# A change to a kernel

A Trainium2 kernel in Tile. Each change is traced through the code before it is run; then its result is given, and at the end why.

## The inputs

From the reference program:

~~~python
D_MODEL = 2048
BATCH = 1
SEQ = 256
DEPTH = 1
FOX_HEADS = 8
FOX_HEAD_DIM = 128
FOX_WIDTH = FOX_HEADS * FOX_HEAD_DIM
NSA_HEADS = 8
NSA_KV_GROUPS = 2
NSA_HPG = NSA_HEADS // NSA_KV_GROUPS
NSA_QK_DIM = 192
NSA_V_DIM = 128
NSA_WIDTH = NSA_HEADS * NSA_V_DIM
CMP_BLOCK = 32
CMP_STRIDE = 16
CMP_HIDDEN = 256
SEL_BLOCK = 64
SEL_TOPK = 16
SEL_LOCAL = 2
FORCE_SCORE = 1.0e4
WINDOW = 512
Q_BLOCK = 128
SEL_Q_CHUNK = 32
KV_K = NSA_KV_GROUPS * NSA_QK_DIM
KV_V = NSA_KV_GROUPS * NSA_V_DIM
D_FF = -(-(8 * D_MODEL) // (3 * 256)) * 256
RMS_EPS = 1e-6
IN_SPLITS = (FOX_WIDTH, FOX_WIDTH, FOX_WIDTH, FOX_HEADS,
             NSA_HEADS * NSA_QK_DIM, KV_K, KV_V, KV_K, KV_V, KV_K, KV_V,
             3 * NSA_HEADS, D_MODEL, D_MODEL)
D_IN = sum(IN_SPLITS)
kernel_name = "hybrid_fox_nsa_gated_parallel_block"
_drawn_inputs = setup_inputs
def setup_inputs(seed: int = 0) -> dict:
    key = jax.random.key(seed)
    ks = jax.random.split(key, 24)
    f32 = jnp.float32
    L = DEPTH
    def nrm(k, shape, fan_in):
        return jax.random.normal(k, shape, f32) * fan_in ** -0.5
    def gain(k, shape):
        return 1.0 + 0.02 * jax.random.normal(k, shape, f32)
    return {
        "x": jax.random.normal(ks[0], (BATCH, SEQ, D_MODEL), f32),
        "norm_attn": gain(ks[1], (L, D_MODEL)),
        "w_in": nrm(ks[2], (L, D_MODEL, D_IN), D_MODEL),
        "fox_f_bias": 3.0 + 0.1 * jax.random.normal(ks[3], (L, FOX_HEADS), f32),
        "fox_q_gain": gain(ks[4], (L, FOX_HEAD_DIM)),
        "fox_k_gain": gain(ks[5], (L, FOX_HEAD_DIM)),
        "nsa_q_gain": gain(ks[6], (L, NSA_QK_DIM)),
        "nsa_kc_gain": gain(ks[7], (L, NSA_QK_DIM)),
        "nsa_ks_gain": gain(ks[8], (L, NSA_QK_DIM)),
        "nsa_kw_gain": gain(ks[9], (L, NSA_QK_DIM)),
        "cmp_pe_k": 0.02 * jax.random.normal(ks[10], (L, CMP_BLOCK, NSA_QK_DIM), f32),
        "cmp_w1_k": nrm(ks[11], (L, CMP_BLOCK * NSA_QK_DIM, CMP_HIDDEN), CMP_BLOCK * NSA_QK_DIM),
        "cmp_w2_k": nrm(ks[12], (L, CMP_HIDDEN, NSA_QK_DIM), CMP_HIDDEN),
        "cmp_pe_v": 0.02 * jax.random.normal(ks[13], (L, CMP_BLOCK, NSA_V_DIM), f32),
        "cmp_w1_v": nrm(ks[14], (L, CMP_BLOCK * NSA_V_DIM, CMP_HIDDEN), CMP_BLOCK * NSA_V_DIM),
        "cmp_w2_v": nrm(ks[15], (L, CMP_HIDDEN, NSA_V_DIM), CMP_HIDDEN),
        "w_up_fox": nrm(ks[16], (L, FOX_WIDTH, D_MODEL), FOX_WIDTH),
        "w_up_nsa": nrm(ks[17], (L, NSA_WIDTH, D_MODEL), NSA_WIDTH),
        "w_out": nrm(ks[18], (L, D_MODEL, D_MODEL), D_MODEL),
        "norm_ffn": gain(ks[19], (L, D_MODEL)),
        "w_ffn_gate": nrm(ks[20], (L, D_MODEL, D_FF), D_MODEL),
        "w_ffn_up": nrm(ks[21], (L, D_MODEL, D_FF), D_MODEL),
        "w_ffn_down": nrm(ks[22], (L, D_FF, D_MODEL), D_FF),
    }
def setup_inputs(seed=0):
    import zlib
    import numpy as np
    out = dict(_drawn_inputs(seed))
    spreads = {}
    factors = {'norm_attn': 6.419,
     'fox_f_bias': 4.567,
     'fox_q_gain': 8.0,
     'fox_k_gain': 8.0,
     'nsa_q_gain': 8.0,
     'nsa_kc_gain': 8.0,
     'nsa_ks_gain': 8.0,
     'nsa_kw_gain': 8.0,
     'cmp_pe_k': 8.0,
     'cmp_pe_v': 43.274,
     'norm_ffn': 4.047}
    for name, (base, spread) in spreads.items():
        noise = np.random.default_rng([zlib.crc32(name.encode()), seed]).standard_normal(out[name].shape)
        drawn = base * np.exp(spread * noise) if base else spread * noise
        out[name] = __import__('jax').numpy.asarray(drawn.astype(out[name].dtype))
    for name, factor in factors.items():
        out[name] = (out[name] * factor).astype(out[name].dtype)
    return out
~~~

## The kernel

This version passes the check below. Parts that the changes do not touch are left out, as marked.

~~~python
from contextlib import ExitStack
import concourse.bass as bass
import concourse.tile as tile
from concourse import mybir
from concourse.masks import make_identity
from concourse._compat import with_exitstack
F32 = mybir.dt.float32
F32R = mybir.dt.float32r
AF = mybir.ActivationFunctionType
ALU = mybir.AluOpType
AX = mybir.AxisListType
P = 128
D = 2048
KB = D // P
T = 256
NT = T // P
DFF = 5632
EPS = 1e-6
NEG = -1.0e30
FH, FD = 8, 128
NH, DK, DV = 8, 192, 128
NCB, STRIDE, CBLK, CHID = 15, 16, 32, 256
# ... lines 23 to 25 left out
RAW_BUFS, SPLIT_BUFS = 5, 4
LOAD_AHEAD, SPLIT_AHEAD = 8, 3
class Chunk:
    hold = False
    def __init__(self, src, nkb, n, mm, pre=None, done=None, need=None):
# ... lines 31 to 36 stand in the diff
    def step(self):
        try:
            self.wait = next(self.gen) or 1
        except StopIteration:
            self.over = True
@with_exitstack
def hybrid_block(ctx: ExitStack, tc: tile.TileContext, x, norm_attn, w_in, fox_f_bias,
# ... lines 44 to 55 left out
    keep = ctx.enter_context(tc.tile_pool(name="keep", bufs=1))
    left = ctx.enter_context(ExitStack())
    ypool = ctx.enter_context(tc.tile_pool(name="ypool", bufs=4, side="right"))
# ... lines 59 to 61 left out
    wpool = right.enter_context(tc.tile_pool(name="wpool", bufs=1, side="right"))
    const = left.enter_context(tc.tile_pool(name="const", bufs=1))
    work = left.enter_context(tc.tile_pool(name="work", bufs=1))
# ... lines 65 to 71 left out
    def u8(pool, shape, dt=F32):
        return pool.tile(shape, dt, tag="u8", name=nm("u8"), bufs=4)
    def wk(shape, tag, bufs, dt=F32):
        pool = keep if tag in ("qs", "sm") else work
        return pool.tile(shape, dt, tag=tag, name=nm(tag), bufs=bufs)
# ... lines 77 to 83 left out
    vec = work.tile([46, P], F32, tag="pt", name="vec", bufs=2)
# ... lines 85 to 87 left out
    fbias = const.tile([P, FH], F32, name="fbias")
    def load_vectors():
# ... lines 90 to 93 left out
        for j, g in enumerate((nsa_q_gain, nsa_kc_gain, nsa_ks_gain, nsa_kw_gain)):
            nc.sync.dma_start(vec[34 + j:35 + j, :], row(g[0:P]))
            for o in (0, DK - P):
                nc.sync.dma_start(vec[38 + j:39 + j, o:o + DK - P], row(g[P:DK]))
        nc.sync.dma_start(pek, cmp_pe_k.rearrange("(j i) d -> j (i d)", i=2))
        nc.sync.dma_start(pev, cmp_pe_v)
        nc.sync.dma_start(fbias, fox_f_bias.partition_broadcast(P))
    vna = work.tile([16, P], F32, tag="pt", name="vna", bufs=2)
# ... lines 102 to 106 left out
    def spawn(gen):
        tk = Task(gen)
        tasks.append(tk)
        return tk
    def finish(tk):
        while not tk.over:
# ... lines 113 to 127 stand in the diff
        eng = nc.scalar if ch is stream[0] else nc.sync
        eng.dma_start(ch.raw[:, :ch.nkb * ch.n].rearrange("p (k n) -> p k n", k=ch.nkb),
                      ch.src.rearrange("(k p) n -> p k n", p=P))
        if ch is stream[0]:
            warm = wk([P, 16], "sm", 11)
            nc.scalar.activation(warm[:, 0:1], ident[:, 0:1], AF.Exp)
    def split(ch):
        m = ch.nkb * ch.n
        hi = wpool.tile([P, 1024], F32R, tag="hi", name=nm("hi"), bufs=SPLIT_BUFS)
# ... lines 137 to 142 stand in the diff
        accs = []
        res = []
        kb1 = 0
        for w in sizes or [2] * (nkb // 2):
            kb0, kb1 = kb1, kb1 + w
            first, last = kb0 == 0, kb1 == nkb
            def pre(first=first):
                if first:
                    accs.extend(bank("acc") for _ in range(NT))
            def mm(ch, kb0=kb0, w=w, first=first, last=last):
                def one(t, j):
# ... lines 154 to 156 left out
                    nc.tensor.matmul(o, h, ch.hi[:, j], start=first and j == 0, stop=False)
                    nc.tensor.matmul(o, h, ch.lo[:, j], start=False, stop=False)
                    nc.tensor.matmul(o, l, ch.hi[:, j], start=False, stop=last and j == w - 1)
# ... lines 160 to 169 left out
            res.append(Chunk(src[kb0 * P:kb1 * P, c0:c0 + n], w, n, mm, pre, fin, nd))
        return res
    vecT = keep.tile([P, 46 + 48 + 32], F32, name="vecT")
    VA, VF, VQ, VK, VNA, VNB, VPK, VPV = 0, 16, 32, 33, 34, 38, 46, 94
    base = const.tile([P, 542], F32, name="base")
    maskF = const.tile([P, 384], F32, name="maskF")
    cvalid = const.tile([P, NH], F32, name="cvalid")
# ... lines 177 to 180 left out
    rx = keep.tile([P, NT], F32, name="rx")
    rh = keep.tile([P, NT], F32, name="rh")
    def constants():
        for o, n, b, st_ in ((0, P, 0, 1), (P, T, -P, 1), (384, P, 0, 1), (512, NCB, CBLK - 1, STRIDE),
                             (527, NCB, CBLK - 1 - P, STRIDE)):
# ... lines 186 to 190 left out
        nc.gpsimd.memset(maskF, 0.0)
        for o, t, n in ((0, 0, P), (P, 1, T)):
            d = maskF[:, o:o + n]
            nc.gpsimd.affine_select(out=d, in_=d, pattern=[[-1, n]], compare_op=ALU.is_ge, fill=NEG,
                                    base=t * P, channel_multiplier=1)
        nc.gpsimd.memset(cvalid, 1.0)
        nc.gpsimd.affine_select(out=cvalid, in_=cvalid, pattern=[[0, NH]], compare_op=ALU.is_ge, fill=0.0,
                                base=-(CBLK - 1), channel_multiplier=1)
        nc.gpsimd.memset(tri, 1.0)
        nc.gpsimd.affine_select(out=tri[:, 0:P], in_=tri[:, 0:P], pattern=[[1, P]],
                                compare_op=ALU.is_ge, fill=0.0, base=0, channel_multiplier=-1)
    tp = bank("tp")
    for _ in range(9):
# ... lines 204 to 217 stand in the diff
        for k in ks:
            b = bank("tp")[:, :T]
            c = q * 512 + k * P
            for t in range(NT):
# ... lines 222 to 228 stand in the diff
            b = bank("tp")
            for j in range(4):
                nc.tensor.transpose(b[:, j * P:(j + 1) * P], srcs[t][:, j * P:(j + 1) * P], ident)
# ... lines 232 to 243 stand in the diff
        nc.scalar.activation(junk[:, :src.shape[-1]], src, AF.Square, accum_out=dst)
    xT = [u8(xpool, [P, 2, 4, T], F32R) for _ in range(4)]
    def x_norm():
        yield 3
        ss = wk([P, 16], "sm", 11)
        for q in range(4):
            for t in range(NT):
                xs = xin[t][:, q * 512:(q + 1) * 512]
                if t:
# ... lines 253 to 270 stand in the diff
        ss = wk([P, 16], "sm", 11)
        for t in range(NT):
            for j in range(nh):
                junk = wk([P, 512], "qs", 4)
                nc.scalar.activation(junk[:, :dk], accs[t][:, c0 + j * dk:c0 + (j + 1) * dk], AF.Square,
                                     scale=rx[:, t:t + 1], accum_out=ss[:, t * nh + j:t * nh + j + 1])
        yield 1
        r = wk([P, 16], "sm", 11)
        rstd_from(r[:, :n], ss[:, :n], dk)
        yield 1
        cf = wk([P, 16], "sm", 11)
# ... lines 282 to 294 stand in the diff
        yield 2
        return qs
    def fox_qk(accs, dst, h0, scale, gcol):
        qs = yield from head_norm(accs, 0, 4, FD, scale)
        for t in range(NT):
            b = bank("tp")
            for j in range(4):
                nc.tensor.transpose(b[:, j * P:(j + 1) * P], qs[t][:, j * P:(j + 1) * P], ident)
            nc.scalar.activation(dst[:, h0:h0 + 4, t * P:(t + 1) * P], b.rearrange("p (h c) -> p h c", h=4),
                                 AF.Copy, scale=vecT[:, gcol:gcol + 1])
            yield 1
    def nsa_heads_T(qs, nh):
        b = bank("tp")
        for j in range(nh):
# ... lines 309 to 311 left out
        b3 = b.rearrange("p (h c) -> p h c", h=4)
        return b3[:, 0:nh], b3[:, 2:2 + nh]
    def put_q(h0, a, b, t):
        da, db = (st[k][:, h0:h0 + 2, t * P:(t + 1) * P] for k in ("nqa", "nqb"))
# ... lines 316 to 330 stand in the diff
        for t in range(NT):
            store(t, *nsa_heads_T(qs[t], nh))
            yield 1
    def put(eng, dst, src, t):
# ... lines 335 to 347 stand in the diff
        for g in range(2):
            fill(kbl[64:P, g, 0:528], 64)
            yield 2
        fill(vcg.rearrange("p a g d -> p (a g d)"))
        for k in pcT:
            yield 2
            fill(k.rearrange("p a t -> p (a t)"))
    spawn(zeros())
    KS, KW = (P, 0), (272, 272 + P)
    vsw = const.tile([P, NT, 2, 2, DV], F32, name="vsw")
# ... lines 358 to 365 stand in the diff
            g3 = accs[t][:, 0:384].rearrange("p (g d) -> p g d", g=2)
            ext = tok[:, t, 640:896].rearrange("p (g d) -> p g d", g=2)
            put("v", ext[:, :, 0:64], g3[:, :, P:DK], t)
            put("v", ext[:, :, 64:P], g3[:, :, 0:64], t)
        st["xa", 0] = spawn(build_xa_k())
    def kv2(accs):
# ... lines 372 to 374 left out
        spawn(nsa_qk(accs, P, 2, 1.0, lambda t, a, b: put_k(2, slice(0, 2), KS[t], P, a, b)))
        st["xa", 1] = spawn(build_xa_v())
    def kv3(accs):
        for t in range(NT):
            put("v", vsw[:, t, 0].rearrange("p g d -> p (g d)"), accs[t][:, 0:256], t)
        v_split(0)
        spawn(nsa_qk(accs, 256, 1, 1.0, lambda t, a, b: put_k(3, slice(0, 1), KW[t], P, a, b)))
    def kv4(accs):
        for t in range(NT):
            put("v", vsw[:, t, 1].rearrange("p g d -> p (g d)"), accs[t][:, DK:DK + 256], t)
        st["gate"] = spawn(nsa_gates([accs[t][:, DK + 256:DK + 280] for t in range(NT)]))
        v_split(1)
        spawn(nsa_qk(accs, 0, 1, 1.0, lambda t, a, b: put_k(3, slice(1, 2), KW[t], P, a, b)))
    gsw = const.tile([P, NH, 6], F32, name="gsw")
    def nsa_gates(srcs):
        e = wk([P, NT, 24], "sg", 2)
        for t in range(NT):
# ... lines 392 to 406 stand in the diff
        b = bank("tp")
        for g in range(2):
            for t in range(NT):
                c = (g * DK, 640 + g * P, g * DK + 64, 384 + g * P)[y]
                nc.tensor.transpose(b[:, (g * 2 + t) * P:(g * 2 + t + 1) * P], tok[:, t, c:c + P], ident)
        nc.scalar.activation(tT[:, y].rearrange("p g t -> p (g t)"), b, AF.Copy)
    def build_xa_k():
# ... lines 414 to 419 left out
        for a in range(2):
            raw = wk([P, 8, 3, 30], "p3", 2)
            for g in range(2):
# ... lines 423 to 439 stand in the diff
        xt = u8(ypool, [P, 32, 60], F32R)
        for a in range(2):
            raw = wk([P, 16, 30], "p3", 2)
# ... lines 443 to 453 stand in the diff
    def cmp_chunks():
        res = []
        for which, w1, nkb in ((0, cmp_w1_k, 48), (1, cmp_w1_v, 32)):
            for kb0 in range(0, nkb, 4):
                def mm(ch, which=which, kb0=kb0):
                    xt = st["xa_t"][2] if which else st["xa_t"][kb0 // 24]
                    o = bank("O")[:60, :CHID]
                    for j in range(4):
                        s = xt[:, kb0 + j if which else (kb0 + j) % 24]
# ... lines 463 to 471 stand in the diff
                                 lambda which=which: [st["xa", which]]))
        return res
    vcg = const.tile([P, 2, 2, DV], F32R, name="vcg")
    pcT = [const.tile([P, 2, T], F32R, name=f"pcT{i}") for i in range(2)]
    def cmp_finish(which):
        yield 1
        b = bank("tp")
        for c in range(2):
            nc.tensor.transpose(b[:, c * 60:(c + 1) * 60], cacc[:, which, c * P:(c + 1) * P], ident[:60, :60])
# ... lines 481 to 494 stand in the diff
        nc.gpsimd.dma_start(wt[:, :, :nd], w2.rearrange("(c p) n -> p c n", p=P))
        yield 2
        if which:
            b = bank("tp")
            for g in range(2):
                for c in range(2):
                    nc.tensor.matmul(b[:15, g * DV:(g + 1) * DV], hid[:, c, g * 15:(g + 1) * 15],
# ... lines 502 to 521 stand in the diff
        nc.tensor.transpose(b[:, 32:62], kn[:30, P:2 * P], ident[:30, :30])
        put_k(1, slice(0, 2), 256, 15, *(b[:, o:o + 30].rearrange("p (g n) -> p g n", g=2) for o in (0, 32)))
    cq = const.tile([P, NT, FH], F32, name="cq")
# ... lines 525 to 554 stand in the diff
        nc.tensor.matmul(b[:FH, P:T], lf[:, 1], tri[:, 0:P], start=False, stop=True)
        nc.tensor.matmul(b[:, 256:264], tri[:, 0:P], lf[:, 0], start=True, stop=True)
# ... lines 557 to 564 stand in the diff
        yield 2
        st["cbc"] = u8(mpool, [P, FH, T])
        nc.gpsimd.dma_start(st["cbc"], cd.partition_broadcast(P))
    def softmax_parts(parts, coef):
        n = len(parts)
# ... lines 570 to 588 stand in the diff
        pb, pt = {}, {}
        for s in range(FH + 2):
            h = s - 2
            if h >= 0:
                o = bank("O")
                nc.tensor.matmul(o[:, 0:T], v[:, 0, h * FD:(h + 1) * FD], pt[h][:, 0:T], start=True, stop=False)
                nc.tensor.matmul(o[:, P:T], v[:, 1, h * FD:(h + 1) * FD], pt[h][:, T:384], start=False, stop=True)
                put_oT(oT, h, o)
            h = s - 1
            if 0 <= h < FH:
                b = bank("tp")
# ... lines 600 to 612 stand in the diff
                nc.tensor.matmul(sc[:, P:384], qT[:, h, P:T], kT[:, h, 0:T], start=True, stop=True)
                pb[h] = wk([P, 768], "p3", 2)
                softmax_parts([(sc[:, P:384], bf[:, P:384], pb[h][:, P:384]),
                               (sc[:, 0:P], bf[:, 0:P], pb[h][:, 0:P])], None)
            yield 3
    def nsa_attention():
        qa, qb = st["nqa"], st["nqb"]
        oT = st["oTn"] = [u8(mpool, [P, NH, T], F32R) for _ in range(2)]
        pb, pt, qsp = {}, {}, {}
# ... lines 622 to 628 stand in the diff
            h = s - 2
            if h >= 0:
                g = h // 4
                o = bank("O")
                ph, pl, p1 = pt.pop(h)
                pc = pcT[h % 2]
                for j, (vh, vl, a, b) in enumerate(((vhl[:, 0, 0, g], vhl[:, 1, 0, g], ph[:, 0:T], pl[:, 0:T]),
                                                    (vhl[:, 0, 1, g], vhl[:, 1, 1, g], ph[:, T:512], pl[:, T:512]),
                                                    (vcg[:, 0, g], vcg[:, 1, g], pc[:, 0], pc[:, 1]))):
# ... lines 638 to 640 left out
                nc.tensor.matmul(o[:, P:T], vsw[:, 1, 0, g], p1[:, 0:P], start=False, stop=False)
                nc.tensor.matmul(o[:, P:T], vsw[:, 1, 1, g], p1[:, P:T], start=False, stop=True)
# ... lines 643 to 645 left out
            if 0 <= h < NH:
                ph, pl = (wk([P, 512], "pt", 2, F32R) for _ in range(2))
                p1 = wk([P, T], "qs", 4)
                pt[h] = ph, pl, p1
                b = bank("tp")
                for j, c in enumerate((512, P, 640, 256)):
                    nc.tensor.transpose(b[:, j * P:(j + 1) * P], pb[h][:, c:c + P], ident)
                b2 = bank("tp")
                for j, c in enumerate((0, 384)):
                    nc.tensor.transpose(b2[:, j * P:(j + 1) * P], pb[h][:, c:c + P], ident)
                for t in range(NT):
# ... lines 657 to 667 stand in the diff
                g = h // 4
                bf = wk([P, 542], "bias", 1)
                nc.scalar.activation(bf, base, AF.Copy, scale=slope[h])
# ... lines 671 to 686 left out
                softmax_parts([(sc[0][:, 0:256], bf[:, 0:256], p[:, 0:256]),
                               (sc[1][:, 0:256], bf[:, P:384], p[:, 256:512]),
                               (sc[2][:, 0:P], bf[:, 384:512], p[:, 512:640]),
                               (sc[2][:, 144:272], bf[:, 384:512], p[:, 640:768]),
                               (sc[2][:, P:143], bf[:, 512:527], p[:, 768:783]),
                               (sc[0][:, 256:271], bf[:, 527:542], p[:, 784:799])], gsw[:, h])
            yield 1 if s else 3
    def fox_evac(key, gcol, h0, scale):
        def done(accs):
            if key not in st:
                st[key] = u8(mpool, [P, FH, T])
            st.setdefault("qk", []).append(spawn(fox_qk(accs, st[key], h0, scale, gcol)))
# ... lines 699 to 706 left out
    def nq_evac(h0, c0):
        def done(accs):
# ... lines 709 to 711 left out
            if c0:
                st["decay"] = spawn(fox_decay([accs[t][:, 0:8] for t in range(NT)]))
            st.setdefault("nq", []).append(spawn(nsa_qk(
                accs, c0, 2, DK ** -0.5, lambda t, a, b: put_q(h0, a, b, t))))
# ... lines 716 to 728 left out
    mid += proj(OFF_FL, 8 + 2 * DK, nq_evac(0, 8))
    mid += proj(OFF_FK + 512, 512, fox_evac("fkT", VK, 4, 1.0))
    tail = proj(OFF_VS, 448, kv3) + proj(OFF_KW + DK, 472, kv4)
    for i in range(1, 4):
        tail += proj(OFF_NQ + 384 * i, 384, nq_evac(2 * i, 0))
    def start_fox(fv_done):
        def done(accs):
            fv_done(accs)
            for tk in st["qk"] + [st["decay"]]:
                finish(tk)
            st["fox"] = spawn(fox_attention())
# ... lines 740 to 743 left out
    for i, ch in enumerate(mid):
# ... lines 745 to 749 left out
    ga = []
    def ga_evac(i):
        def done(accs):
            if i == 0:
                for tk in st["nq"] + [st["gate"], st["cmp", 0], st["cmp", 1], st["fox"]]:
                    finish(tk)
                ga.extend(u8(mpool, [P, D]) for _ in range(NT))
                st["nsa"] = spawn(nsa_attention())
            for t in range(NT):
                put("av"[t], ga[t][:, i * 512:(i + 1) * 512], accs[t], t)
            if i == 3:
                for t in range(NT):
                    nc.scalar.activation(ga[t], ga[t], AF.Sigmoid)
        return done
    for i in range(4):
        stream += proj(OFF_GA + 512 * i, 512, ga_evac(i))
    def up_a_evac(i):
# ... lines 767 to 773 stand in the diff
    for i in range(4):
        stream += gemm(w_up_fox, i * 512, 512, 8, stat_o("oTf"), up_a_evac(i))
    mT = [None] * 8
    mtask, msrc = {}, {}
    SW = (0, 2, 4)
    def gb_evac(i):
        def done(accs):
            st["gb"] = []
            for t in range(NT):
                g = wk([P, 512], "qs", 4)
                nc.scalar.activation(g, accs[t], AF.Sigmoid, scale=rx[:, t:t + 1])
# ... lines 785 to 791 left out
                yield 1
    def up_b_evac(i):
        def done(accs):
# ... lines 795 to 802 stand in the diff
        return done
    for i in range(4):
        stream += proj(OFF_GB + 512 * i, 512, gb_evac(i))
# ... lines 806 to 808 left out
    def open2():
        left.close()
        pools[2] = left.enter_context(tc.tile_pool(name="pool2", bufs=1, reuse_waits="tile"))
# ... lines 812 to 814 left out
    def p2(shape, tag, bufs, dt=F32):
        return pools[2].tile(shape, dt, tag=tag, name=nm(tag), bufs=bufs)
    def p3(shape, tag, bufs, dt=F32):
        return pools[3].tile(shape, dt, tag=tag, name=nm(tag), bufs=bufs)
# ... lines 819 to 832 left out
    def put_plain(dst, b, gains):
        if gains is None:
            d0, d1 = (dst[:, o].rearrange("p k t -> p (k t)") for o in range(2))
            nc.scalar.activation(d0, b, AF.Copy)
            nc.vector.tensor_tensor(d1, b, d0.bitcast(F32), op=ALU.subtract)
            return
        src = [b[:, k * T:(k + 1) * T] for k in range(2)]
        for k in range(2):
            nc.scalar.activation(dst[:, 0, k], src[k], AF.Copy, scale=gains[k])
        for k in range(2):
            nc.vector.scalar_tensor_tensor(dst[:, 1, k], src[k], gains[k], dst[:, 0, k].bitcast(F32),
                                           op0=ALU.mult, op1=ALU.subtract)
    def put_seven(dst, b, gains):
        d0, d1 = (dst[:, o].rearrange("p o t -> p (o t)") for o in range(2))
# ... lines 847 to 849 left out
        else:
            for k in range(2):
                nc.scalar.activation(a[:, k * T:(k + 1) * T], b[:, k * T:(k + 1) * T], AF.Copy, scale=gains[k])
# ... lines 853 to 855 left out
        nc.vector.tensor_tensor(fo[:, 1], bo[:, 1], bo[:, 0], op=ALU.subtract)
        nc.vector.tensor_tensor(fo[:, 0], bo[:, 3], bo[:, 0], op=ALU.subtract)
        nc.vector.scalar_tensor_tensor(fo[:, 2], fo[:, 0], -1.0, bo[:, 1], op0=ALU.mult, op1=ALU.subtract)
        nc.vector.tensor_tensor(fo[:, 3], bo[:, 2], fo[:, 2], op=ALU.add)
# ... lines 860 to 865 left out
    def transpose_pair(make, srcs, c, kp, sevens, gains=None, where="tp"):
# ... lines 867 to 872 left out
        dst = make(kp)
# ... lines 874 to 877 left out
    class Pair:
        def __init__(self, unit, kp, seven, srcs, mm, pre=None, mid=None, done=None, need=None):
            self.unit, self.kp, self.seven, self.srcs, self.mm = unit, kp, seven, srcs, mm
            self.pre, self.mid, self.done, self.need = pre, mid, done, need
            self.parts = 2 if seven else 1
            self.hold = False
            self.raw = None
            self.op = []
# ... lines 886 to 891 left out
        def split(self, n):
            mk = (p2, p2, p3, p3)[n % PARTS]
            hi, lo = (mk([P, 4, 512], k, 2, F32R) for k in ("hi8", "lo8"))
            src, m = self.raw, 4
            if self.seven:
                if not self.op:
# ... lines 898 to 903 left out
                    src, m = w[:, 1:4], 3
                else:
                    src = self.sums
# ... lines 907 to 913 left out
    def unit(order, sevens, srcs, act, done, need, hooks=None, add=None):
# ... lines 915 to 928 left out
        def mm_seven(ch):
            a = act(ch.kp)
            o0 = a.shape[2] - 7
            for key in ("m1 m2 m3 m5 m7 m6 m4" if seen else "m1 m5 m7 m6 m2 m4 m3").split():
                o, part, slot_ = {"m1": (0, 0, 0), "m2": (1, 0, 1), "m3": (6, 0, 2), "m4": (2, 1, 3),
                                  "m5": (3, 1, 0), "m6": (5, 1, 2), "m7": (4, 1, 1)}[key]
                hi, lo = ch.op[part]
                mac(key, a[:, 0, o0 + o], a[:, 1, o0 + o], hi[:, slot_], lo[:, slot_])
        def mm_plain(ch):
            a = act(ch.kp)
            hi, lo = ch.op[0]
            for c in range(2):
                if c and ch.mid:
                    ch.mid()
                for t in range(NT):
                    for k in range(2):
                        sl = ((1, 2), (0, 3))[c][k]
                        if a.shape[2] == 8:
                            ah, al = (a[:, o, ((1, 2), (0, 3))[t][k]] for o in range(2))
                        else:
                            ah, al = (a[:, o, k, t * P:(t + 1) * P] for o in range(2))
# ... lines 950 to 970 left out
        for j, kp in enumerate(order):
# ... lines 972 to 977 left out
            pre, mid = hooks.get((j, 0)), hooks.get((j, 1))
# ... lines 979 to 982 left out
    def add_rows(src, c0):
        def add(c):
# ... lines 985 to 989 left out
    hs = {}
# ... lines 991 to 1008 left out
    def h_rms():
        s2 = wk([P, 16], "sm", 11)
# ... lines 1011 to 1018 left out
    hid = {}
# ... lines 1020 to 1025 left out
        hid[f, a] = transpose_pair(lambda kp: home(g, kp, sevens), hsrc[f], a * 256, (f - f0) * 2 + a, sevens,
                                   where="acc")
# ... lines 1028 to 1051 left out
    def down_unit(g, i, order, hooks):
        f0, f1 = GROUPS[g]
        done, add = down(g, i)
# ... lines 1055 to 1130 left out
    for i, ch in enumerate(stream):
        if i < ffn:
            run_att(i, ch)
        if i >= ffn and ch.pre:
            ch.pre()
        if i + 8 >= ffn:
            run_ffn(i)
        if ch.need:
            for tk in ch.need():
                finish(tk)
        if i < ffn and ch.pre:
            ch.pre()
# ... lines 1143 to 1145 left out
            transpose_gain(xT[q], xin, q, VA, ks)
        if ch.done:
            ch.done()
        while late:
# ... lines 1150 to 1163 stand in the diff
_OUTS = [((1, 256, 2048), "float32")]
def kernel(**inputs):
    import numpy as _np
    import concourse.bacc as _bacc
# ... lines 1168 to 1172 left out
    for name in _INS:
        a = _np.ascontiguousarray(inputs[name])
        arrays[f"in_{name}_dram"] = a
        args.append(nc.dram_tensor(f"in_{name}_dram", a.shape, _mybir.dt.from_np(a.dtype), kind="ExternalInput").ap())
    for i, (shape, dtype) in enumerate(_OUTS):
        dt = _mybir.dt.from_np(_np.dtype(dtype))
        args.append(nc.dram_tensor(f"out_{i}_dram", shape, dt, kind="ExternalOutput").ap())
# ... lines 1180 to 1184 left out
~~~

## The check

Each version is built for the chip and then run in the instruction-level simulator with its race detector on. The run must end, and the outputs must be finite and agree with the reference within bounds. A version can fail by a data race, a semaphore race, a deadlock, NaN or inf, wrong values, a read of memory that it has not written, or a refusal by the build. The simulator fills memory that was never written with NaN and refuses most reads of bytes that still belong to an earlier tile. Tile gives a tile its slot at its first write; tiles of one tag take their slots in the order in which the code first writes them, while other ready work may be reordered; a deadlock over slots is found when the kernel is built. The race detector takes semaphore waits and drains, with what follows from them, as order. Queue order serves between TensorE's matmuls and transposes, except in the row-tile case below; on another engine it does not order a compute instruction's write after an earlier compute instruction's read, whatever the distance. It also counts as data races, when nothing orders them, two engines on one PSUM bank and 32-partition quadrant, reads included; two matmuls from different row tiles of one tiling mode into one bank and quadrant; and two Pool instructions in which different Q7 cores both read or both write the same 16 partitions, the cores being counted from each operand's start partition. A wait on an engine's compute instruction covers its earlier compute instructions. Most reads of SBUF or PSUM bytes last written under another tensor's name are refused, padding included.

## Change 1, to the kernel above

~~~diff
--- before.py
+++ after.py
@@ -31,6 +31,17 @@
         self.src, self.nkb, self.n, self.mm = src, nkb, n, mm
         self.pre, self.done, self.need = pre, done, need
         self.raw = self.hi = self.lo = None
+class Metered:
+    def __init__(self, eng):
+        self.eng, self.n = eng, 0
+    def __getattr__(self, name):
+        def issue(*a, **k):
+            m = 1
+            for d in (k["out"] if "out" in k else a[0]).shape[1:]:
+                m *= d
+            self.n += m + 64
+            return getattr(self.eng, name)(*a, **k)
+        return issue
 class Task:
     def __init__(self, gen):
         self.gen, self.wait, self.over = gen, 0, False
@@ -113,15 +124,19 @@
             tk.step()
         if tk in tasks:
             tasks.remove(tk)
-    def slot():
-        left = 2
+    ve = Metered(nc.vector)
+    room = [0, 0]
+    def gain_room(n):
+        room[0] = min(room[0] + n - (ve.n - room[1]), 3000)
+        room[1] = ve.n
+    def slot(every=False):
         for tk in list(tasks):
             if tk.over:
                 continue
             tk.wait -= 1
-            if tk.wait <= 0 and left:
+            if tk.wait <= 0 and (every or room[0] > 0):
                 tk.step()
-                left -= 1
+                gain_room(0)
         tasks[:] = [tk for tk in tasks if not tk.over]
     def load(ch):
         ch.raw = wpool.tile([P, 1024], F32, tag="raw", name=nm("raw"), bufs=RAW_BUFS)
@@ -137,6 +152,7 @@
         lo = wpool.tile([P, 1024], F32R, tag="lo", name=nm("lo"), bufs=SPLIT_BUFS)
         nc.scalar.activation(hi[:, :m], ch.raw[:, :m], AF.Copy)
         nc.vector.tensor_tensor(lo[:, :m], ch.raw[:, :m], hi[:, :m].bitcast(F32), op=ALU.subtract)
+        ve.n += m + 64
         ch.hi = hi[:, :m].rearrange("p (k n) -> p k n", k=ch.nkb)
         ch.lo = lo[:, :m].rearrange("p (k n) -> p k n", k=ch.nkb)
     def gemm(src, c0, n, nkb, stat, done, need=None, sizes=None):
@@ -204,14 +220,14 @@
         nc.tensor.matmul(tp[:, 0:P], ident, ident, start=True, stop=True)
     tp = bank("tp")
     nc.tensor.transpose(tp[:, 0:16], vna, ident[:16, :16])
-    nc.vector.tensor_copy(vecT[:, 0:16], tp[:, 0:16])
+    ve.tensor_copy(vecT[:, 0:16], tp[:, 0:16])
     def vectors():
         tp = bank("tp")
         nc.tensor.transpose(tp[:, 0:46], vec[0:46, :], ident[:46, :46])
         for y in range(3):
             nc.tensor.transpose(tp[:, VPK + 16 * y:VPK + 16 * y + 16], pek[:, y * P:(y + 1) * P], ident[:16, :16])
         nc.tensor.transpose(tp[:, VPV:VPV + 32], pev, ident[:32, :32])
-        nc.vector.tensor_copy(vecT[:, 16:126], tp[:, 16:126])
+        ve.tensor_copy(vecT[:, 16:126], tp[:, 16:126])
     def stat_of(tiles):
         return lambda kb, t, part: tiles[kb // 4][:, part, kb % 4, t * P:(t + 1) * P]
     def transpose_gain(dst, srcs, q, gcol, ks=range(4)):
@@ -222,7 +238,7 @@
                 nc.tensor.transpose(b[:, t * P:(t + 1) * P], srcs[t][:, c:c + P], ident)
             g = vecT[:, gcol + q * 4 + k:gcol + q * 4 + k + 1]
             nc.scalar.activation(dst[:, 0, k], b, AF.Copy, scale=g)
-            nc.vector.scalar_tensor_tensor(dst[:, 1, k], b, g, dst[:, 0, k].bitcast(F32),
+            ve.scalar_tensor_tensor(dst[:, 1, k], b, g, dst[:, 0, k].bitcast(F32),
                                            op0=ALU.mult, op1=ALU.subtract)
     def transpose_plain(dst, srcs):
         for t in range(NT):
@@ -232,12 +248,12 @@
             b3 = b.rearrange("p (k c) -> p k c", k=4)
             hi = dst[:, 0, :, t * P:(t + 1) * P]
             nc.scalar.activation(hi, b3, AF.Copy)
-            nc.vector.tensor_tensor(dst[:, 1, :, t * P:(t + 1) * P], b3, hi.bitcast(F32), op=ALU.subtract)
+            ve.tensor_tensor(dst[:, 1, :, t * P:(t + 1) * P], b3, hi.bitcast(F32), op=ALU.subtract)
             yield 1
     def rstd_from(dst, ssq, n):
         w = ssq.shape[-1]
         v = wk([P, 16], "sm", 11)
-        nc.vector.tensor_scalar(v[:, :w], ssq, 1.0 / n, EPS, op0=ALU.mult, op1=ALU.add)
+        ve.tensor_scalar(v[:, :w], ssq, 1.0 / n, EPS, op0=ALU.mult, op1=ALU.add)
         nc.gpsimd.tensor_tensor(dst, v[:, :w], nhalf[:, :w], op=ALU.pow)
     def row_ssq(dst, src):
         junk = wk([P, 512], "qs", 4)
@@ -253,18 +269,18 @@
                     row_ssq(ss[:, 4 + q:5 + q], xs)
                 else:
                     junk = wk([P, 512], "qs", 4)
-                    nc.vector.tensor_tensor_reduce(out=junk, in0=xs, in1=xs, scale=1.0, scalar=0.0, op0=ALU.mult,
+                    ve.tensor_tensor_reduce(out=junk, in0=xs, in1=xs, scale=1.0, scalar=0.0, op0=ALU.mult,
                                                    op1=ALU.add, accum_out=ss[:, q:q + 1])
             if q < 3:
                 yield 3
         s2 = wk([P, 16], "sm", 11)
-        nc.vector.tensor_reduce(s2[:, :NT], ss[:, :8].rearrange("p (t q) -> p t q", t=NT), axis=AX.X, op=ALU.add)
+        ve.tensor_reduce(s2[:, :NT], ss[:, :8].rearrange("p (t q) -> p t q", t=NT), axis=AX.X, op=ALU.add)
         rstd_from(rx, s2[:, :NT], D)
         yield 3
         vectors()
         yield 3
         constants()
-    spawn(x_norm())
+    xn = spawn(x_norm())
     st = {"xa_t": [None] * 3}
     def head_norm(accs, c0, nh, dk, scale):
         n = NT * nh
@@ -282,13 +298,13 @@
         qs = []
         for t in range(NT):
             sl = slice(t * nh, (t + 1) * nh)
-            nc.vector.tensor_scalar(cf[:, sl], r[:, sl], rx[:, t:t + 1], float(scale), op0=ALU.mult, op1=ALU.mult)
+            ve.tensor_scalar(cf[:, sl], r[:, sl], rx[:, t:t + 1], float(scale), op0=ALU.mult, op1=ALU.mult)
             q = wk([P, 512], "qs", 4)
             src = accs[t][:, c0:c0 + nh * dk].rearrange("p (h d) -> p h d", h=nh)
             q3 = q.rearrange("p (h d) -> p h d", d=P if dk == P else 2 * P)[:, :nh]
-            nc.vector.tensor_tensor(q3[:, :, 0:dk], src, cf[:, sl].unsqueeze(2).to_broadcast([P, nh, dk]), op=ALU.mult)
+            ve.tensor_tensor(q3[:, :, 0:dk], src, cf[:, sl].unsqueeze(2).to_broadcast([P, nh, dk]), op=ALU.mult)
             if dk > P:
-                nc.vector.tensor_tensor(q3[:, :, dk:2 * P], src[:, :, P:dk],
+                ve.tensor_tensor(q3[:, :, dk:2 * P], src[:, :, P:dk],
                                         cf[:, sl].unsqueeze(2).to_broadcast([P, nh, dk - P]), op=ALU.mult)
             qs.append(q)
             yield 1
@@ -316,15 +332,15 @@
         g = vecT[:, VNB:VNB + 1]
         nc.scalar.activation(da, a, AF.Copy, scale=vecT[:, VNA:VNA + 1])
         nc.scalar.activation(db, b, AF.Copy, scale=g)
-        nc.vector.scalar_tensor_tensor(db[64:P], b[64:P], g[64:P], db[64:P].bitcast(F32),
+        ve.scalar_tensor_tensor(db[64:P], b[64:P], g[64:P], db[64:P].bitcast(F32),
                                        op0=ALU.mult, op1=ALU.subtract)
     def put_k(gi, groups, c, n, a, b):
         ga_, gb_ = vecT[:, VNA + gi:VNA + gi + 1], vecT[:, VNB + gi:VNB + gi + 1]
         ah, al, bh, bl = (k[:, groups, c:c + n] for k in (kah, kal, kbh, kbl[0:64]))
         nc.scalar.activation(ah, a, AF.Copy, scale=ga_)
         nc.scalar.activation(bh, b, AF.Copy, scale=gb_)
-        nc.vector.scalar_tensor_tensor(al, a, ga_, ah.bitcast(F32), op0=ALU.mult, op1=ALU.subtract)
-        nc.vector.scalar_tensor_tensor(bl, b[0:64], gb_[0:64], bh[0:64].bitcast(F32),
+        ve.scalar_tensor_tensor(al, a, ga_, ah.bitcast(F32), op0=ALU.mult, op1=ALU.subtract)
+        ve.scalar_tensor_tensor(bl, b[0:64], gb_[0:64], bh[0:64].bitcast(F32),
                                        op0=ALU.mult, op1=ALU.subtract)
     def nsa_qk(accs, c0, nh, scale, store):
         qs = yield from head_norm(accs, c0, nh, DK, scale)
@@ -335,13 +351,13 @@
         if eng == "a":
             nc.scalar.activation(dst, src, AF.Copy, scale=rx[:, t:t + 1])
         else:
-            nc.vector.tensor_scalar(dst, src, rx[:, t:t + 1], None, op0=ALU.mult)
+            ve.tensor_scalar(dst, src, rx[:, t:t + 1], None, op0=ALU.mult)
     kah, kal, kbh, kbl = (const.tile([P, 2, 528], F32R, name=n) for n in ("kah", "kal", "kbh", "kbl"))
     zcol = const.tile([P, 1], F32, name="zcol")
-    nc.vector.memset(zcol, 0.0)
+    ve.memset(zcol, 0.0)
     def zeros():
         def fill(dst, p0=0):
-            nc.vector.tensor_copy(dst, zcol[p0:P].to_broadcast([P - p0, dst.shape[-1]]))
+            ve.tensor_copy(dst, zcol[p0:P].to_broadcast([P - p0, dst.shape[-1]]))
         yield 8
         for k in (kah, kal, kbh, kbl):
             fill(k[:, :, 271])
@@ -358,8 +374,9 @@
     vhl = const.tile([P, 2, 2, 2, DV], F32R, name="vhl")
     def v_split(j):
         nc.scalar.activation(vhl[:, 0, j], vsw[:, 0, j], AF.Copy)
-        nc.vector.tensor_tensor(vhl[:, 1, j], vsw[:, 0, j], vhl[:, 0, j].bitcast(F32), op=ALU.subtract)
+        ve.tensor_tensor(vhl[:, 1, j], vsw[:, 0, j], vhl[:, 0, j].bitcast(F32), op=ALU.subtract)
     def kv1(accs):
+        finish(xn)
         tok = st["tok"] = u8(mpool, [P, NT, 1024])
         for t in range(NT):
             put("a", tok[:, t, 0:512], accs[t], t)
@@ -392,15 +409,15 @@
             put("v", e[:, t], srcs[t], t)
         nc.scalar.activation(e, e, AF.Exp, scale=-1.0)
         yield 5
-        nc.vector.tensor_scalar(e, e, 1.0, None, op0=ALU.add)
+        ve.tensor_scalar(e, e, 1.0, None, op0=ALU.add)
         g = wk([P, NT, 24], "sg", 2)
-        nc.vector.reciprocal(g, e)
+        ve.reciprocal(g, e)
         yield 1
         g4 = g.rearrange("p t (h c) -> p t h c", c=3)
         for j, (t, c) in enumerate(((1, 1), (1, 2), (0, 1), (0, 2))):
-            nc.vector.tensor_copy(gsw[:, :, j], g4[:, t, :, c])
-        nc.vector.tensor_tensor(gsw[:, :, 4], g4[:, 0, :, 0], cvalid, op=ALU.mult)
-        nc.vector.tensor_copy(gsw[:, :, 5], g4[:, 1, :, 0])
+            ve.tensor_copy(gsw[:, :, j], g4[:, t, :, c])
+        ve.tensor_tensor(gsw[:, :, 4], g4[:, 0, :, 0], cvalid, op=ALU.mult)
+        ve.tensor_copy(gsw[:, :, 5], g4[:, 1, :, 0])
         yield 1
     def tok_transpose(y):
         tok, tT = st["tok"], st["tT"]
@@ -423,17 +440,17 @@
                 for y, lo, hi, par in ((0, 0, P, 0), (1, 0, 64, 0), (1, 64, P, 1), (2, 0, P, 1)):
                     src = tT[lo:hi, y, g].rearrange("p (n j i) -> p j n i", j=8, i=2)[:, :, a:a + 15, par]
                     pe = vecT[lo:hi, VPK + 16 * y + 8 * a:VPK + 16 * y + 8 * a + 8]
-                    nc.vector.tensor_tensor(raw[lo:hi, :, y, g * 15:(g + 1) * 15], src,
+                    ve.tensor_tensor(raw[lo:hi, :, y, g * 15:(g + 1) * 15], src,
                                             pe.unsqueeze(2).to_broadcast([hi - lo, 8, 15]), op=ALU.add)
             yield 1
             xt = u8(ypool, [P, 24, 60], F32R)
             r2 = raw.rearrange("p j y n -> p (j y) n")
             nc.scalar.activation(xt[:, :, 0:30], r2, AF.Copy)
-            nc.vector.tensor_tensor(xt[:, :, 30:60], r2, xt[:, :, 0:30].bitcast(F32), op=ALU.subtract)
+            ve.tensor_tensor(xt[:, :, 30:60], r2, xt[:, :, 0:30].bitcast(F32), op=ALU.subtract)
             xa[a] = xt
             yield 1
     def build_xa_v():
-        yield 9
+        yield 4
         tT = st["tT"]
         tok_transpose(3)
         yield 1
@@ -443,11 +460,11 @@
             for g in range(2):
                 src = tT[:, 3, g].rearrange("p (n i) -> p i n", i=16)[:, :, a:a + 15]
                 pe = vecT[:, VPV + 16 * a:VPV + 16 * a + 16]
-                nc.vector.tensor_tensor(raw[:, :, g * 15:(g + 1) * 15], src,
+                ve.tensor_tensor(raw[:, :, g * 15:(g + 1) * 15], src,
                                         pe.unsqueeze(2).to_broadcast([P, 16, 15]), op=ALU.add)
             sl = slice(16 * a, 16 * a + 16)
             nc.scalar.activation(xt[:, sl, 0:30], raw, AF.Copy)
-            nc.vector.tensor_tensor(xt[:, sl, 30:60], raw, xt[:, sl, 0:30].bitcast(F32), op=ALU.subtract)
+            ve.tensor_tensor(xt[:, sl, 30:60], raw, xt[:, sl, 0:30].bitcast(F32), op=ALU.subtract)
             yield 1
         st["xa_t"][2] = xt
     cacc = wk([60, 2, CHID], "pt", 2)
@@ -463,9 +480,9 @@
                         nc.tensor.matmul(o, s, ch.hi[:, j], start=j == 0, stop=False)
                         nc.tensor.matmul(o, s, ch.lo[:, j], start=False, stop=j == 3)
                     if kb0 == 0:
-                        nc.vector.tensor_copy(cacc[:, which], o)
+                        ve.tensor_copy(cacc[:, which], o)
                     else:
-                        nc.vector.tensor_tensor(cacc[:, which], o, cacc[:, which], op=ALU.add)
+                        ve.tensor_tensor(cacc[:, which], o, cacc[:, which], op=ALU.add)
                 last = kb0 + 4 == nkb
                 fin = (lambda which=which: st.__setitem__(("cmp", which), spawn(cmp_finish(which)))) if last else None
                 res.append(Chunk(w1[kb0 * P:(kb0 + 4) * P, :], 4, CHID, mm, None, fin,
@@ -481,14 +498,14 @@
         hs = wk([P, 2, 60], "qs", 4)
         nc.scalar.activation(hs.rearrange("p c n -> p (c n)"), b[:, 0:120], AF.Copy)
         pre = wk([P, 2, 30], "cs", 4)
-        nc.vector.tensor_tensor(pre, hs[:, :, 0:30], hs[:, :, 30:60], op=ALU.add)
+        ve.tensor_tensor(pre, hs[:, :, 0:30], hs[:, :, 30:60], op=ALU.add)
         e = wk([P, 2, 30], "cs", 4)
         nc.scalar.activation(e, pre, AF.Exp, scale=-1.0)
-        nc.vector.tensor_scalar(e, e, 1.0, None, op0=ALU.add)
+        ve.tensor_scalar(e, e, 1.0, None, op0=ALU.add)
         rc = wk([P, 2, 30], "cs", 4)
-        nc.vector.reciprocal(rc, e)
+        ve.reciprocal(rc, e)
         hid = wk([P, 2, 30], "cs", 4)
-        nc.vector.tensor_tensor(hid, pre, rc, op=ALU.mult)
+        ve.tensor_tensor(hid, pre, rc, op=ALU.mult)
         w2 = cmp_w2_v if which else cmp_w2_k
         nd = DV if which else DK
         wt = wk([P, 2, DK], "qs", 4)
@@ -502,20 +519,20 @@
                                      wt[:, c, :DV], start=c == 0, stop=c == 1)
             b3 = b[:15, :2 * DV].rearrange("p (g d) -> p g d", g=2)
             nc.scalar.activation(vcg[:NCB, 0], b3, AF.Copy)
-            nc.vector.tensor_tensor(vcg[:NCB, 1], b3, vcg[:NCB, 0].bitcast(F32), op=ALU.subtract)
+            ve.tensor_tensor(vcg[:NCB, 1], b3, vcg[:NCB, 0].bitcast(F32), op=ALU.subtract)
             return
         b = bank("tp")
         for c in range(2):
             nc.tensor.matmul(b[:30, :DK], hid[:, c], wt[:, c], start=c == 0, stop=c == 1)
         ss = wk([P, 16], "sm", 11)
         kn = wk([P, 512], "qs", 4)
-        nc.vector.tensor_copy(kn[:30, :DK], b[:30, :DK])
+        ve.tensor_copy(kn[:30, :DK], b[:30, :DK])
         junk = wk([P, 512], "qs", 4)
         nc.scalar.activation(junk[:30, :DK], kn[:30, :DK], AF.Square, accum_out=ss[:30, 0:1])
-        nc.vector.tensor_scalar(ss[:30, 1:2], ss[:30, 0:1], 1.0 / DK, EPS, op0=ALU.mult, op1=ALU.add)
+        ve.tensor_scalar(ss[:30, 1:2], ss[:30, 0:1], 1.0 / DK, EPS, op0=ALU.mult, op1=ALU.add)
         nc.gpsimd.tensor_tensor(ss[:30, 2:3], ss[:30, 1:2], nhalf[:30, 0:1], op=ALU.pow)
-        nc.vector.tensor_scalar(kn[:30, :DK], kn[:30, :DK], ss[:30, 2:3], None, op0=ALU.mult)
-        nc.vector.tensor_copy(kn[:30, DK:2 * P], kn[:30, P:DK])
+        ve.tensor_scalar(kn[:30, :DK], kn[:30, :DK], ss[:30, 2:3], None, op0=ALU.mult)
+        ve.tensor_copy(kn[:30, DK:2 * P], kn[:30, P:DK])
         yield 2
         b = bank("tp")
         nc.tensor.transpose(b[:, 0:30], kn[:30, 0:P], ident[:30, :30])
@@ -525,30 +542,30 @@
     def fox_decay(srcs):
         z = wk([P, NT, FH], "fd", 8)
         for t in range(NT):
-            nc.vector.scalar_tensor_tensor(z[:, t], srcs[t], rx[:, t:t + 1], fbias, op0=ALU.mult, op1=ALU.add)
+            ve.scalar_tensor_tensor(z[:, t], srcs[t], rx[:, t:t + 1], fbias, op0=ALU.mult, op1=ALU.add)
         az = wk([P, NT, FH], "fd", 8)
-        nc.vector.scalar_tensor_tensor(az, z, -1.0, z, op0=ALU.mult, op1=ALU.max)
+        ve.scalar_tensor_tensor(az, z, -1.0, z, op0=ALU.mult, op1=ALU.max)
         u = wk([P, NT, FH], "fd", 8)
         nc.scalar.activation(u, az, AF.Exp, scale=-1.0)
         yield 1
         d = wk([P, NT, FH], "fd", 8)
-        nc.vector.tensor_scalar(d, u, 2.0, None, op0=ALU.add)
+        ve.tensor_scalar(d, u, 2.0, None, op0=ALU.add)
         s = wk([P, NT, FH], "fd", 8)
-        nc.vector.reciprocal(s, d)
-        nc.vector.tensor_tensor(s, s, u, op=ALU.mult)
+        ve.reciprocal(s, d)
+        ve.tensor_tensor(s, s, u, op=ALU.mult)
         s2 = wk([P, NT, FH], "fd", 8)
-        nc.vector.tensor_tensor(s2, s, s, op=ALU.mult)
+        ve.tensor_tensor(s2, s, s, op=ALU.mult)
         yield 1
         p = wk([P, NT, FH], "fd", 8)
-        nc.vector.tensor_scalar(p, s2, 2.0 / 19, 2.0 / 17, op0=ALU.mult, op1=ALU.add)
+        ve.tensor_scalar(p, s2, 2.0 / 19, 2.0 / 17, op0=ALU.mult, op1=ALU.add)
         for k in range(15, 0, -2):
             if k % 4 == 3:
                 yield 1
-            nc.vector.tensor_tensor(p, p, s2, op=ALU.mult)
-            nc.vector.tensor_scalar(p, p, 2.0 / k, None, op0=ALU.add)
-        nc.vector.tensor_tensor(p, p, s, op=ALU.mult)
+            ve.tensor_tensor(p, p, s2, op=ALU.mult)
+            ve.tensor_scalar(p, p, 2.0 / k, None, op0=ALU.add)
+        ve.tensor_tensor(p, p, s, op=ALU.mult)
         lf = wk([P, NT, FH], "fd", 8)
-        nc.vector.scalar_tensor_tensor(lf, z, 0.0, p, op0=ALU.min, op1=ALU.subtract)
+        ve.scalar_tensor_tensor(lf, z, 0.0, p, op0=ALU.min, op1=ALU.subtract)
         yield 4
         b = bank("tp")
         nc.tensor.matmul(b[:FH, 0:T], lf[:, 0], tri, start=True, stop=False)
@@ -557,8 +574,8 @@
         nc.tensor.matmul(b[:, 264:272], tri[:, P:T], lf[:, 0], start=True, stop=False)
         nc.tensor.matmul(b[:, 264:272], tri[:, 0:P], lf[:, 1], start=False, stop=True)
         nct = wk([FH, T], "qs", 4)
-        nc.vector.tensor_scalar(nct, b[:FH, 0:T], -1.0, None, op0=ALU.mult)
-        nc.vector.tensor_copy(cq.rearrange("p t h -> p (t h)"), b[:, 256:272])
+        ve.tensor_scalar(nct, b[:FH, 0:T], -1.0, None, op0=ALU.mult)
+        ve.tensor_copy(cq.rearrange("p t h -> p (t h)"), b[:, 256:272])
         yield 1
         cd = dram.tile([FH, T], F32, name="cd")
         nc.gpsimd.dma_start(cd, nct)
@@ -570,19 +587,19 @@
         mx = wk([P, 6], "mx", 4)
         sm = wk([P, 6], "mx", 4)
         for j, (s, b, o) in enumerate(parts):
-            nc.vector.tensor_tensor_reduce(out=o, in0=s, in1=b, scale=-1.0, scalar=3.0e38, op0=ALU.add,
+            ve.tensor_tensor_reduce(out=o, in0=s, in1=b, scale=-1.0, scalar=3.0e38, op0=ALU.add,
                                            op1=ALU.min, accum_out=mx[:, j:j + 1])
             nc.scalar.activation(o, o, AF.Exp, bias=mx[:, j:j + 1], scale=-1.0, accum_out=sm[:, j:j + 1])
-        nc.vector.tensor_scalar(sm[:, :n], sm[:, :n], 1e-30, None, op0=ALU.max)
+        ve.tensor_scalar(sm[:, :n], sm[:, :n], 1e-30, None, op0=ALU.max)
         rc = wk([P, 6], "mx", 4)
-        nc.vector.reciprocal(rc[:, :n], sm[:, :n])
+        ve.reciprocal(rc[:, :n], sm[:, :n])
         if coef is not None:
-            nc.vector.tensor_tensor(rc[:, :n], rc[:, :n], coef, op=ALU.mult)
+            ve.tensor_tensor(rc[:, :n], rc[:, :n], coef, op=ALU.mult)
         for j, (s, b, o) in enumerate(parts):
-            nc.vector.tensor_scalar(o, o, rc[:, j:j + 1], None, op0=ALU.mult)
+            ve.tensor_scalar(o, o, rc[:, j:j + 1], None, op0=ALU.mult)
     def put_oT(dst, h, o):
         nc.scalar.activation(dst[0][:, h], o[:, :T], AF.Copy)
-        nc.vector.tensor_tensor(dst[1][:, h], o[:, :T], dst[0][:, h].bitcast(F32), op=ALU.subtract)
+        ve.tensor_tensor(dst[1][:, h], o[:, :T], dst[0][:, h].bitcast(F32), op=ALU.subtract)
     def fox_attention():
         qT, kT, v, cbc = st["fqT"], st["fkT"], st["fv"], st["cbc"]
         oT = st["oTf"] = [u8(ypool, [P, FH, T], F32R) for _ in range(2)]
@@ -600,13 +617,13 @@
                 for j in range(3):
                     nc.tensor.transpose(b[:, j * P:(j + 1) * P], pb[h][:, j * P:(j + 1) * P], ident)
                 pt[h] = wk([P, 512], "pt", 2)
-                nc.vector.tensor_copy(pt[h][:, 0:384], b[:, 0:384])
+                ve.tensor_copy(pt[h][:, 0:384], b[:, 0:384])
             h = s
             if h < FH:
                 bf = wk([P, 384], "bias", 1)
-                nc.vector.scalar_tensor_tensor(bf[:, 0:P], cbc[:, h, 0:P], cq[:, 0, h:h + 1], maskF[:, 0:P],
+                ve.scalar_tensor_tensor(bf[:, 0:P], cbc[:, h, 0:P], cq[:, 0, h:h + 1], maskF[:, 0:P],
                                                op0=ALU.add, op1=ALU.add)
-                nc.vector.scalar_tensor_tensor(bf[:, P:384], cbc[:, h], cq[:, 1, h:h + 1], maskF[:, P:384],
+                ve.scalar_tensor_tensor(bf[:, P:384], cbc[:, h], cq[:, 1, h:h + 1], maskF[:, P:384],
                                                op0=ALU.add, op1=ALU.add)
                 sc = bank("S")
                 nc.tensor.matmul(sc[:, 0:P], qT[:, h, 0:P], kT[:, h, 0:P], start=True, stop=True)
@@ -622,7 +639,7 @@
         def q_split(h):
             q = qsp[h] = wk([P, 2, T], "qs", 4, F32R)
             nc.scalar.activation(q[:, 0], qa[:, h], AF.Copy)
-            nc.vector.tensor_tensor(q[:, 1], qa[:, h], q[:, 0].bitcast(F32), op=ALU.subtract)
+            ve.tensor_tensor(q[:, 1], qa[:, h], q[:, 0].bitcast(F32), op=ALU.subtract)
         q_split(0)
         yield 1
         for s in range(NH + 2):
@@ -657,11 +674,11 @@
                     c = 768 + 16 * t
                     nc.tensor.transpose(b2[:NCB, 256 + t * P:256 + (t + 1) * P], pb[h][:, c:c + NCB], ident)
                 nc.scalar.activation(ph[:, 0:512], b, AF.Copy)
-                nc.vector.tensor_copy(p1, b2[:, 0:T])
+                ve.tensor_copy(p1, b2[:, 0:T])
                 pc = pcT[h % 2]
                 nc.scalar.activation(pc[:NCB, 0], b2[:NCB, T:512], AF.Copy)
-                nc.vector.tensor_tensor(pl[:, 0:512], b, ph[:, 0:512].bitcast(F32), op=ALU.subtract)
-                nc.vector.tensor_tensor(pc[:NCB, 1], b2[:NCB, T:512], pc[:NCB, 0].bitcast(F32), op=ALU.subtract)
+                ve.tensor_tensor(pl[:, 0:512], b, ph[:, 0:512].bitcast(F32), op=ALU.subtract)
+                ve.tensor_tensor(pc[:NCB, 1], b2[:NCB, T:512], pc[:NCB, 0].bitcast(F32), op=ALU.subtract)
                 yield 1
             h = s
             if h < NH:
@@ -767,7 +784,7 @@
         def done(accs):
             sl = slice(i * 512, (i + 1) * 512)
             for t in range(NT):
-                nc.vector.tensor_tensor(ga[t][:, sl], accs[t], ga[t][:, sl], op=ALU.mult)
+                ve.tensor_tensor(ga[t][:, sl], accs[t], ga[t][:, sl], op=ALU.mult)
         return done
     def stat_o(key):
         return lambda kb, t, part: st[key][part][:, kb, t * P:(t + 1) * P]
@@ -795,8 +812,8 @@
             ms = []
             for t in range(NT):
                 m = st["gb"][t]
-                nc.vector.tensor_tensor(m, accs[t], m, op=ALU.mult)
-                nc.vector.tensor_tensor(m, m, ga[t][:, i * 512:(i + 1) * 512], op=ALU.add)
+                ve.tensor_tensor(m, accs[t], m, op=ALU.mult)
+                ve.tensor_tensor(m, m, ga[t][:, i * 512:(i + 1) * 512], op=ALU.add)
                 ms.append(m)
             msrc[i] = ms
             mtask[i] = spawn(merge(i, ms))
@@ -1150,14 +1167,15 @@
             late.pop()()
         if i >= ffn:
             ch.free()
-            slot()
-            slot()
+            slot(True)
+            slot(True)
             continue
         ch.raw = ch.hi = ch.lo = None
+        gain_room(920 if ch.nkb == 4 else 216 * 6 * ch.nkb * ch.n // 512)
         if ch.nkb < 4:
             slot()
     while tasks:
-        slot()
+        slot(True)
 _INS = ["x", "norm_attn", "w_in", "fox_f_bias", "fox_q_gain", "fox_k_gain", "nsa_q_gain", "nsa_kc_gain",
         "nsa_ks_gain", "nsa_kw_gain", "cmp_pe_k", "cmp_w1_k", "cmp_w2_k", "cmp_pe_v", "cmp_w1_v",
         "cmp_w2_v", "w_up_fox", "w_up_nsa", "w_out", "norm_ffn", "w_ffn_gate", "w_ffn_up", "w_ffn_down"]
~~~

### Trace

**Step 1. Hunks in order.**
- `Metered`: forwards a call to `nc.vector` and adds the output's free size plus 64 to `n`.
- `slot`: the cap of two steps becomes a budget `room`, with `every=True` to ignore it.
- `split`: adds `m + 64` to `ve.n`. The instruction is the same.
- Many `nc.vector.` calls become `ve.` with unchanged operands.
- `xn = spawn(x_norm())`, and `kv1` begins with `finish(xn)`.
- `build_xa_v`: `yield 9` becomes `yield 4`.
- Main loop: `gain_room(...)` per attention chunk; `slot(True)` in the ffn part and in the last drain.

No tile, tag, bank, shape or access pattern changes. What changes is the order in which tasks' instructions are written into the code.

**Step 2. Does the wrapper forward every call?** `__init__` sets `eng` and `n` as plain attributes, so `__getattr__` is reached only for method names. The output is `k["out"]` for the two `tensor_tensor_reduce` sites and `a[0]` elsewhere, and every other converted call passes its output first. Some outputs are whole tiles (`zcol`, `az`, `g`, `p1`). `act(ch.kp)` results, built by `dst = make(kp)`, are read with `a.shape[2]`, so tiles appear to carry `shape`. For `zcol` [128,1] the product is 1 and n grows by 65. `ve` is set inside `hybrid_block` before the first printed `ve.tensor_copy(vecT...)`. The instruction issued has the same operands, so legality of engine and memory is untouched.

**Step 3. Budget by numbers.** A chunk with nkb 2 and n 512 gains 216·6·2·512/512 = 2592; its split costs 1024+64 = 1088. Net is 1504 a chunk. At the first chunk three splits (576, 576 and 1088), the 80 and 65 of the two early instructions, and 640 of `transpose_gain` have been charged and 1296 gained, so room is near −1700. The next three chunks bring 1296−1088 = 208, 2592−1088−640 = 864 and 2592−1088 = 1504, so room turns positive around the fourth chunk. `min(..., 3000)` has no floor, but debt is repaid by every chunk. No task is starved for good.

**Step 4. Is `rx` or `vecT` read before x_norm writes it?** x_norm now starts late: the first step alone returns wait 3, then three more yields of 3 follow before `rstd_from(rx, ...)`. By the eighth chunk it can be unfinished. `kv1` reads `rx` in `put("a", tok[:, t, 0:512], accs[t], t)`. The new first line, `finish(xn)`, runs all remaining steps, including `vectors()` and `constants()`, before that read. The place of `kv1` in the stream is in omitted lines; the placement of the line suggests it is the first consumer. `finish` removes the task from the list outside a slot loop, so the list is not changed during iteration.

**Step 5. Is `st["tT"]` present with the shorter wait?** `build_xa_v` reads `tT = st["tT"]` after 4 slots. `build_xa_k` was spawned in `kv1`, a whole gemm before `kv2`'s `done` if the gemms are adjacent: 8 slots, then 4 more. Debt after `finish(xn)` is a few thousand at most, repaid in two or three chunks, and `build_xa_k` stands earlier in `tasks`. The lines that set `tT` are left out. `tok_transpose(3)` reads tok columns 384 to 640; `build_xa_v` is spawned at the end of `kv2`, after whatever `kv2` writes. It writes its own `tT[:, 3]`. Cmp chunks then call `finish` on `st["xa", which]` through `need`, so `xt` is complete before its matmuls.

**Step 6. Can `zeros` now overwrite live data?** `fill(vcg...)` must precede `vcg[:NCB, 0]` in `cmp_finish(1)`, and the pcT fills must precede `nsa_attention`. Nothing finishes `zeros` by name. It is the second task spawned, and `slot` walks in spawn order, so it gets room before all others but `x_norm`. Its costs are small: 66 four times, 592 a group, then 576. Its waits sum to roughly 20 slots. `cmp_finish(1)` comes after the 32-block v weights, themselves after kv1 and kv2 and interleaved in `mid`, where cmp chunks run no slot. The exact interleave is unseen, but the old wait counts held the same minimum, so the fills come at most a few slots later, from the early debt only. Column 271 is touched by no `put_k`: 256 plus 15 ends at 270, and 272 starts KW.

**Step 7. Tags with more tasks in flight.** Now three or more cheap steps may run in one slot. "qs" has 4 slots. If tasks A, B and C interleave, a fifth qs tile waits for A's `q0`, whose last reader is the transpose of `qs[0]`. That transpose itself needs only a tp bank and no later qs tile, so the slot likely comes free. For "sm" (11), A's `ss` is freed only after `v`, a later sm tile. A cycle needs 10 sm tiles between them. With one yield between, another task adds at most two, so five or six concurrent head_norm tasks would be needed. They are spawned about a gemm (8 slots) apart and have short waits; the old cap of two made them linger longer. Forced `finish` of four `qk` tasks could pass a half-done task, but earlier-spawned ones are normally complete after 8 to 16 chunks.

**Step 8. PSUM accumulators.** `head_norm` reads accs in four steps of small cost (about 66+320+192 for the t steps with two heads). The fox steps cost about 2000 and stand before the nq tasks; a slot may be consumed by fox, but fox then waits 3 slots, so nq tasks progress. Accs are released well before two gemms have gone by.

**Step 9. fd, p3, pt, u8.** `fox_decay` uses 8 fd tiles of 8. In `softmax_parts` all mx tiles stay within one step. `cacc` ("pt") is last read in `cmp_finish`, and `ga_evac(0)` finishes both cmp tasks before nsa's two pt tiles. mpool's `u8` needs `tok` and `tT` dead before fox's tiles; starting xa_v five slots sooner moves their last readers earlier, which eases this.

**Step 10. nsa_attention before gb.** About 40 chunks lie between `ga_evac(0)` and the first gb. Budget is 40·1504 ≈ 60000, less about 6000 for puts and mults. One head costs near 1182·2 for the two softmax passes, plus 320+320+320+576+320 and small parts: roughly 4400, or 35000 for eight. It fits, so its qs use does not become more tangled with gb's held `m` tiles than before. The reader of `oTn` and its `need` are in omitted lines.

**Step 11. The ffn part.** `slot(True)` twice a chunk runs every due task; merge tasks only progress sooner than under a cap of two. `gain_room(0)` is bookkeeping. `while tasks: slot(True)` decrements waits and ends. Unmetered `nc.vector` calls there do not matter, since room is ignored.

**Step 12. Races.** Tile derives its semaphores from the new order of accesses, so, the row-tile case apart, reordering brings no unordered pair by itself.

**Step 13. Weighing.** No certain fault emerges. The riskiest access is `rx` in `kv1`, closed by `finish(xn)`; next is `st["tT"]` after four slots, supported by `build_xa_k`'s earlier place in `tasks`. The remaining risk is a slot cycle over qs, sm or u8 in an order set by unseen stream lines. The forecast is a pass.

Verdict before the run: it passes the check (chance of passing: 77 in 100).

### Result

The version passed the check.

## Why change 1 passed

A near version read memory that it had not written, or went out of bounds:

~~~text
RuntimeError: Attempt to read data for sbuf tensor rx_104 (id: 20) accessed memory that's uninitialized
~~~

From that version to this one:

~~~diff
--- before.py
+++ after.py
@@ -281,5 +281,5 @@
         yield 3
         constants()
-    spawn(x_norm())
+    xn = spawn(x_norm())
     st = {"xa_t": [None] * 3}
     def head_norm(accs, c0, nh, dk, scale):
@@ -377,4 +377,5 @@
         ve.tensor_tensor(vhl[:, 1, j], vsw[:, 0, j], vhl[:, 0, j].bitcast(F32), op=ALU.subtract)
     def kv1(accs):
+        finish(xn)
         tok = st["tok"] = u8(mpool, [P, NT, 1024])
         for t in range(NT):
~~~

Metering delays the task that writes `rx`. `x_norm` pauses four times with `yield 3` before it reaches `rstd_from(rx, s2[:, :NT], D)`. Even when each step runs as soon as it is due, that is the thirteenth slot. `slot` now also requires `room[0] > 0`, and room starts in debt, so the steps come later. `kv1` reads `rx` at once, in `put("a", tok[:, t, 0:512], accs[t], t)`, as the scale.

The near version has `spawn(x_norm())` without a name and no finish. Its run stopped with an uninitialized read of `rx_104`. The two differing places are `xn = spawn(x_norm())` and `finish(xn)` at the head of `kv1`. `finish` steps the task until it is over, so the write of `rx`, the copy in `vectors()` and `constants()` are all issued before `kv1`'s reads.

The rule comes from the message and the stated check: most reads of bytes not yet written are refused, as this one was. Tile derives waits from the order in which accesses are written, so it cannot supply a write that comes later in the code. The near message does not name the reader; `put` in `kv1` is likely. In the kernel before the change only slot counting protected this read: two due tasks could step per slot, and `x_norm` stands first.

On a chip. No chip run of this version is shown, and a pass in the simulator leaves that open.

The trace in hindsight. The forecast was right. Step 4 decided it, by closing the late `rx` with `finish(xn)`. It leaned on the position of `kv1`, in left-out lines; the near run supports it.

Step 3, "debt is repaid by every chunk": a cmp chunk gains 920 and charges 1088 for its split and 320 for `cacc`, net −488.

Step 6, "roughly 20 slots": the waits sum to 8+2+2+2+2 = 16.

Step 8, "about 66+320+192": with two heads of 192 the middle term is 384+64 = 448. "The fox steps cost about 2000": a full one charges 320+448+512+1024+132 = 2436.

Steps 5, 6, 7 and 10 rested partly on left-out stream lines. The pass settles their doubts about `tT`, the fills and slot cycles for this build.

To carry over. When a change makes cooperative tasks step by a budget instead of a fixed count, list each tile a task writes and check that its first reader forces that task to finish or otherwise comes after the write in the code. Include chunks whose charge exceeds their gain when judging how late a task can be.
